# A change to a kernel

A Trainium2 kernel in Tile. Each change is traced through the code before it is run; then its result is given, and at the end why.

## The inputs

From the reference program:

~~~python
D_MODEL = 1024
BATCH = 1
SEQ = 512
DEPTH = 2
DEC_BATCH = 1
DEC_SEQ = 256
PAST_LEN = 128
HEAD_DIM = 64
A_WIDTH = D_MODEL // 2
A_HEADS = A_WIDTH // HEAD_DIM
B_WIDTH = D_MODEL - A_WIDTH
IN_AB = 3 * A_WIDTH + 3 * B_WIDTH
DILATED_BRANCHES = ((128, 1), (512, 4), (2048, 16))
CONV_WIDTH = 3
ROPE_THETA = 500000.0
ROPE_DIM = HEAD_DIM // 4
RWKV_HEAD = 64
RWKV_HEADS = D_MODEL // RWKV_HEAD
DECAY_LORA = 64
AAA_LORA = 64
GATE_LORA = 128
GN_EPS = 64e-5
N_MEM = 256
CA_HEADS = 4
CA_HEAD_DIM = D_MODEL // CA_HEADS
FF_RAW = -(-8 * D_MODEL // 3)
D_FF = -(-FF_RAW // 256) * 256
N_EVEN = (DEPTH + 1) // 2
N_ODD = DEPTH // 2
RMS_EPS = 1e-6
NEG_INF = -1e30
kernel_name = 'hybrid_dilated_conv_rwkv7_encoder'
~~~

The reference program's inputs, by name, type and shape:

~~~text
x_prompt: float32 [1, 512, 1024]
x_sample: float32 [1, 256, 1024]
mem_prompt: float32 [1, 256, 1024]
mem_sample: float32 [1, 256, 1024]
norm_mix: float32 [2, 1024]
norm_cross: float32 [2, 1024]
norm_mem: float32 [2, 1024]
norm_ffn: float32 [2, 1024]
norm_final: float32 [1024]
ab_w_in: float32 [1, 1024, 3072]
ab_w_out: float32 [1, 1024, 1024]
ab_conv: float32 [1, 3, 512]
rw_mu: float32 [1, 6, 1024]
rw_wr: float32 [1, 1024, 1024]
rw_wk: float32 [1, 1024, 1024]
rw_wv: float32 [1, 1024, 1024]
rw_wo: float32 [1, 1024, 1024]
rw_w0: float32 [1, 2, 1024]
rw_w1: float32 [1, 2, 1024, 64]
rw_w2: float32 [1, 2, 64, 1024]
rw_a0: float32 [1, 2, 1024]
rw_a1: float32 [1, 2, 1024, 64]
rw_a2: float32 [1, 2, 64, 1024]
rw_g1: float32 [1, 1024, 128]
rw_g2: float32 [1, 128, 1024]
rw_kk: float32 [1, 1024]
rw_ka: float32 [1, 1024]
rw_rk: float32 [1, 16, 64]
rw_lnx_w: float32 [1, 1024]
rw_lnx_b: float32 [1, 1024]
ca_wq: float32 [2, 1024, 1024]
ca_wkv: float32 [2, 1024, 2048]
ca_wo: float32 [2, 1024, 1024]
ffn_wgu: float32 [2, 1024, 5632]
ffn_wdown: float32 [2, 2816, 1024]
~~~

## The kernel

This version passes the check below. Parts that the changes do not touch are left out, as marked.

~~~python
from contextlib import ExitStack, contextmanager
import concourse.bass as bass
import concourse.tile as tile
from concourse import mybir
from concourse.masks import make_identity
F32 = mybir.dt.float32
F32R = mybir.dt.float32r
I32 = mybir.dt.int32
AF = mybir.ActivationFunctionType
OP = mybir.AluOpType
AX = mybir.AxisListType
PSUM = bass.MemoryType.PSUM
D = 1024
KT = 8
SP, SS = 512, 256
T = SP + SS
SEQS = ((0, SP), (SP, T))
# ... lines 18 to 20 left out
class Net:
# ... lines 22 to 26 left out
        self.tp = pool("tp", 2)
# ... lines 28 to 57 left out
    def consts(self):
        nc, a = self.nc, self.a
        self.ident = self.cst.tile([128, 128], F32, name="ident")
# ... lines 61 to 63 left out
        rows, self.col = [], {}
# ... lines 65 to 77 left out
        for t0 in range(0, n_rows, 128):
            n = min(128, n_rows - t0)
            stage = self.tp.tile([128, 128], F32, name="pstage", bufs=1)
            for i, rr in enumerate(rows):
# ... lines 82 to 88 left out
                flat = bass.AP(tensor=f.tensor, offset=f.offset + (lo - i) * 128, ap=[[128, hi - lo], [1, 128]])
                nc.sync.dma_start(stage[lo - t0:hi - t0, :], flat)
            ps = self.psm.tile([128, 128], F32, name="sm")
# ... lines 92 to 96 left out
    def load_x(self, srcs):
        nc = self.nc
        for src, (s0, s1) in zip(srcs, SEQS):
            for t0 in range(s0, s1, 128):
                st = self.ph.tile([128, D], F32, name="xstage", bufs=3)
                nc.sync.dma_start(st, src[t0 - s0:t0 - s0 + 128, :])
                for h in range(2):
                    ps = self.psm.tile([128, 4, 128], F32, name="sm")
# ... lines 105 to 125 left out
    def spread(self, y, n):
        nc = self.nc
        bc = self.big("bc").rearrange("p (t c) -> p t c", t=6)
        nc.vector.tensor_copy(bc[:, :n], y[:, :n].unsqueeze(2).to_broadcast([128, n, 128]))
        ps = self.pmm.tile([128, T], F32, name="mm")
# ... lines 131 to 137 left out
        ps = self.psm.tile([128, 8], F32, name="sm")
# ... lines 139 to 142 left out
    def split(self, src, g=None, n=T, tag="xs", bufs=16):
# ... lines 144 to 154 left out
    def norm_in(self, name, l):
        nc = self.nc
        out, acc = [], None
        for m in range(KT):
            out.append(self.split(self.x[m], self.p(name, l, m)))
            sq = self.big("sq")
# ... lines 161 to 186 left out
    def mm(self, ps, w, xs, start=True, stop=True, seqs=SEQS):
        nc = self.nc
        hi, lo = w
        n = len(xs)
        for k in range(n):
            xh, xl = xs[k]
            wh, wl = hi[:, k, :], lo[:, k, :]
            for s0, s1 in seqs:
                nc.tensor.matmul(ps[:, s0:s1], lhsT=wh, rhs=xh[:, s0:s1], start=start and k == 0, stop=False)
                nc.tensor.matmul(ps[:, s0:s1], lhsT=wh, rhs=xl[:, s0:s1], start=False, stop=False)
                nc.tensor.matmul(ps[:, s0:s1], lhsT=wl, rhs=xh[:, s0:s1], start=False, stop=stop and k == n - 1)
    def ffn(self, l):
# ... lines 199 to 201 left out
        for h0, h1 in ((0, 8), (8, 16), (16, 22)):
            hid = []
            for j in range(h0, h1, 2):
                wg = self.wcols(gu, 0, 8, j * 128, 256)
                wu = self.wcols(gu, 0, 8, DFF + j * 128, 256)
                for i in range(2):
                    pg = self.pmm.tile([128, T], F32, name="mm")
# ... lines 209 to 211 left out
                    th = self.big("th")
                    nc.scalar.activation(th, g, AF.Tanh, scale=0.5)
                    pu = self.pmm.tile([128, T], F32, name="mm")
# ... lines 215 to 219 left out
                    hid.append(self.split(u, tag="hid", bufs=16))
            for m, w in enumerate(self.wcols(dn, h0 * 128, h1 - h0, 0, D)):
                ps = self.pmm.tile([128, T], F32, name="mm")
                self.mm(ps, w, hid)
                nc.vector.tensor_add(self.x[m], self.x[m], ps)
    def mem_kv(self, l):
        nc, a = self.nc, self.a
        ss = self.tp.tile([128, 4], F32, name="mss")
        st = []
        for t in range(4):
            st.append(self.mst.tile([128, D], F32, name="mst", bufs=4))
            nc.sync.dma_start(st[t], a[("mem_prompt", "mem_sample")[t // 2]][(t % 2) * 128:(t % 2) * 128 + 128, :])
            sq = self.mst.tile([128, D], F32, name="msq", bufs=1)
            nc.scalar.activation(sq, st[t], AF.Square, accum_out=ss[:, t:t + 1])
        r = self.rsqrt(ss, 4, RMS_EPS, 1.0 / D)
        for t in range(4):
            nc.vector.tensor_scalar_mul(st[t], st[t], r[:, t:t + 1])
        ms = []
        for m in range(KT):
            ps = self.psm.tile([128, 512], F32, name="sm")
            for t in range(4):
                nc.tensor.transpose(ps[:, t * 128:(t + 1) * 128], st[t][:, m * 128:(m + 1) * 128], self.ident)
            ms.append(self.split(ps, self.p("norm_mem", l, m), 512))
        K = self.kv.tile([128, KT, 512], F32, name="K")
        V = self.kv.tile([128, 4, D], F32, name="V")
        for m, w in enumerate(self.wcols(a["ca_wkv"][l], 0, 8, 0, 2 * D)):
            ps = self.pmm.tile([128, T], F32, name="mm")
            self.mm(ps, w, ms, seqs=((0, 512),))
            if m < KT:
                nc.scalar.copy(K[:, m, :], ps[:, :512])
                continue
            m -= KT
            v = self.big("vT")[:, :512]
            nc.scalar.copy(v, ps[:, :512])
            p2 = self.psm.tile([128, 4, 128], F32, name="sm")
            for t in range(4):
                nc.tensor.transpose(p2[:, t, :], v[:, t * 128:(t + 1) * 128], self.ident)
            nc.vector.tensor_copy(V[:, :, m * 128:(m + 1) * 128], p2)
        return K, V
    def ca(self, l, kv):
# ... lines 260 to 263 left out
        for h in range(4):
            q = []
            for i in range(2):
                ps = self.pmm.tile([128, T], F32, name="mm")
                self.mm(ps, next(wq), xs)
                q.append(self.ph.tile([128, T], F32, name="q", bufs=3))
                nc.vector.tensor_mul(q[i], ps, rstd)
            pT = self.ph.tile([128, 2, T], F32, name="pT", bufs=1)
            for t2 in range(3):
                s = t2 // 2
                ps = self.psm.tile([128, 2, NMEM], F32, name="sm")
# ... lines 275 to 280 left out
                nc.vector.reduce_max(mx, ps, axis=AX.X, negate=True)
# ... lines 282 to 284 left out
                for i in range(2):
                    nc.scalar.activation(p[:, i], ps[:, i], AF.Exp, bias=mx[:, i:i + 1], scale=1.0 / 16,
# ... lines 287 to 290 left out
                p2 = self.psm.tile([128, 2, 2, 128], F32, name="sm")
                for i in range(2):
                    for f in range(2):
                        nc.tensor.transpose(p2[:, f, i, :], p[:, i, f * 128:(f + 1) * 128], self.ident)
                nc.scalar.copy(pT[:, :, t2 * 256:(t2 + 1) * 256], p2.rearrange("p f i t -> p f (i t)"))
            o = []
            for c in range(2):
                ps = self.pmm.tile([128, T], F32, name="mm")
                for s, (s0, s1) in enumerate(SEQS):
                    for f in range(2):
                        nc.tensor.matmul(ps[:, s0:s1], lhsT=V[:, 2 * s + f, (2 * h + c) * 128:(2 * h + c + 1) * 128],
                                         rhs=pT[:, f, s0:s1], start=f == 0, stop=f == 1)
                o.append(self.split(ps, tag="o", bufs=4))
            for m, w in enumerate(self.wcols(a["ca_wo"][l], h * 256, 2, 0, D)):
                ps = self.pmm.tile([128, T], F32, name="mm")
                self.mm(ps, w, o)
                nc.vector.tensor_add(self.x[m], self.x[m], ps)
    def mixer0_tables(self, pool):
# ... lines 309 to 312 left out
        for i in range(2):
            for s0, s1 in SEQS:
                nc.sync.dma_start(self.rot[i][:, s0:s1], a["rot"][i, :, :s1 - s0])
        self.cnt = pool.tile([128, NS], BF, name="cnt")
        self.mask = pool.tile([128, NS], BF, name="mask")
        ph = self.ph
# ... lines 319 to 322 left out
        g = ph.tile([128, NS], F32, name="g2")
        nc.gpsimd.iota(d, pattern=[[1, NS]], base=-384, channel_multiplier=-1)
        nc.vector.tensor_copy(df, d)
        for i, (win, dil) in enumerate(((128, 1), (512, 4), (2048, 16))):
            nc.vector.tensor_scalar(g, df, float(win // 2), None, op0=OP.is_le)
            nc.vector.tensor_scalar(f, df, float(-(win // 2)), None, op0=OP.is_ge)
            nc.vector.tensor_mul(f, f, g)
            if dil > 1:
                nc.vector.tensor_single_scalar(b, d, dil - 1, op=OP.bitwise_and)
                nc.vector.tensor_copy(g, b)
                nc.vector.tensor_scalar(g, g, 0.0, None, op0=OP.is_equal)
# ... lines 334 to 338 left out
        nc.vector.tensor_scalar(self.mask, self.cnt, 0.0, -1e30, op0=OP.is_equal, op1=OP.mult)
    def mixer0(self):
# ... lines 341 to 345 left out
        def proj(col, scale=1.0, tag="t", bufs=6):
            ps = self.pmm.tile([128, T], F32, name="mm")
            self.mm(ps, next(self.wcols(w_in, 0, 8, col, 128)), xs)
            z = self.big("z") if tag == "t" else self.ph.tile([128, T], F32, name="z", tag=tag, bufs=bufs)
            nc.vector.scalar_tensor_tensor(z, ps, scale, rstd, op0=OP.mult, op1=OP.mult)
# ... lines 351 to 358 left out
        for p in range(4):
# ... lines 360 to 363 left out
            for h in range(2):
                ps = self.psm.tile([128, 3, 128], F32, name="sm")
                for i in range(3):
                    nc.tensor.transpose(ps[:, i, :], v[:, (3 * h + i) * 128:(3 * h + i + 1) * 128], self.ident)
                nc.scalar.copy(V[:, 3 * h:3 * h + 3, :], ps)
            py = self.pmm.tile([128, T], F32, name="mm")
            for h in range(2):
                hs = slice(64 * h, 64 * h + 64)
                pts = [self.ph.tile([128, 4, 512], F32, name="pT0", bufs=1), self.ph.tile([128, 2, 256], F32, name="pT1", bufs=1)]
                for s, (s0, s1) in enumerate(SEQS):
                    n = s1 - s0
                    pT = pts[s]
                    for t in range(n // 128):
                        off = 384 - 128 * t
                        ps = self.psm.tile([128, 512], F32, name="sm")
                        nc.tensor.matmul(ps[:, :n], lhsT=q[hs, s0 + t * 128:s0 + t * 128 + 128], rhs=k[hs, s0:s1],
# ... lines 380 to 382 left out
                        nc.vector.tensor_tensor_reduce(e[:, :n], ps[:, :n], mask[:, off:off + n], -1.0, 3e38,
                                                       OP.add, OP.min, mx)
                        nc.scalar.activation(e[:, :n], e[:, :n], AF.Exp, bias=mx, scale=-1.0)
                        den = self.tp.tile([128, 1], F32, name="den0")
                        nc.vector.tensor_tensor_reduce(e[:, :n], e[:, :n], cnt[:, off:off + n], 1.0, 0.0,
                                                       OP.mult, OP.add, den)
                        nc.vector.reciprocal(den, den)
                        nc.vector.tensor_scalar_mul(e[:, :n], e[:, :n], den)
                        p2 = self.psm.tile([128, 4, 128], F32, name="sm")
                        for i in range(n // 128):
                            nc.tensor.transpose(p2[:, i, :], e[:, i * 128:(i + 1) * 128], self.ident)
                        nc.scalar.copy(pT[:, :, t * 128:(t + 1) * 128], p2[:, :n // 128])
                    for i in range(n // 128):
                        nc.tensor.matmul(py[hs, s0:s1], lhsT=V[:, s0 // 128 + i, hs], rhs=pT[:, i, :],
                                         start=i == 0, stop=i == n // 128 - 1)
            ya = self.split(py, tag="y", bufs=8)
            cg = proj(2048 + p * 128)
            h = proj(2560 + p * 128)
            U = self.ph.tile([128, T + 4], F32, name="U")
            yb = proj(1536 + p * 128)
            for i, (s0, s1) in enumerate(SEQS):
                o = 1 + 2 * i
                nc.gpsimd.memset(U[:, s0 + o - 1:s0 + o], 0.0)
                nc.gpsimd.memset(U[:, s1 + o:s1 + o + 1], 0.0)
                nc.vector.tensor_mul(U[:, s0 + o:s1 + o], cg[:, s0:s1], h[:, s0:s1])
                nc.vector.tensor_scalar_mul(h[:, s0:s1], U[:, s0 + o:s1 + o], self.cw(1, p))
                nc.vector.scalar_tensor_tensor(h[:, s0:s1], U[:, s0 + o - 1:s1 + o - 1], self.cw(0, p), h[:, s0:s1],
                                               op0=OP.mult, op1=OP.add)
                nc.vector.scalar_tensor_tensor(h[:, s0:s1], U[:, s0 + o + 1:s1 + o + 1], self.cw(2, p), h[:, s0:s1],
                                               op0=OP.mult, op1=OP.add)
            nc.vector.tensor_mul(h, h, yb)
            ybs = self.split(h, tag="y", bufs=8)
            wa = self.wcols(w_out, p * 128, 1, 0, D)
            wb = self.wcols(w_out, 512 + p * 128, 1, 0, D)
            for m in range(KT):
                ps = self.pmm.tile([128, T], F32, name="mm")
                self.mm(ps, next(wa), [ya], stop=False)
                self.mm(ps, next(wb), [ybs], start=False)
                nc.vector.tensor_add(self.x[m], self.x[m], ps)
    def cw(self, j, p):
        c = self.col["ab_conv"] + 4 * j + p
        return self.par[:, c:c + 1]
    def mixer1_tables(self, c):
# ... lines 426 to 447 stand in the diff
        k0 = self.col["rw_ka"]
        self.ka = c.tile([128, 2, 8], F32, name="ka2")
        nc.vector.tensor_scalar(self.ka[:, 0, :], self.par[:, k0:k0 + 8], 0.5, None, op0=OP.mult)
        nc.vector.tensor_scalar(self.ka[:, 1, :], self.par[:, k0:k0 + 8], -0.5, 1.0, op0=OP.mult, op1=OP.add)
        self.half = c.tile([128, 4, 8], F32, name="half")
        for i, nm in enumerate(("rw_w0", "rw_a0")):
            k0 = self.col[nm]
            nc.vector.tensor_scalar(self.half[:, 2 * i:2 * i + 2, :].rearrange("p a b -> p (a b)"),
                                    self.par[:, k0:k0 + 16], 0.5, None, op0=OP.mult)
    def mixer1_proj(self, dram, lora):
        nc, a = self.nc, self.a
        acc = None
        xsave = []
        for m in range(KT):
            sq = self.big("sq")
            xsave.append(dram.tile([128, T], F32, name=f"xsave{m}"))
            nc.sync.dma_start(xsave[m], self.x[m])
            if acc is None:
                acc = self.nrm.tile([128, T], F32, name="acc", bufs=1)
                nc.scalar.activation(acc, self.x[m], AF.Square)
            else:
                nc.scalar.activation(sq, self.x[m], AF.Square)
                nc.vector.tensor_add(acc, acc, sq)
        rstd = self.rstd(acc)
        xn = []
        for m in range(KT):
            z = self.ph.tile([128, T + 4], F32, name=f"xn{m}")
            xn.append(z)
            for i, (s0, s1) in enumerate(SEQS):
                o = 1 + 2 * i
                nc.gpsimd.memset(z[:, s0 + o - 1:s0 + o], 0.0)
                nc.gpsimd.memset(z[:, s1 + o:s1 + o + 1], 0.0)
                n = z[:, s0 + o:s1 + o]
                nc.vector.scalar_tensor_tensor(n, self.x[m][:, s0:s1], self.p("norm_mix", 1, m), rstd[:, s0:s1],
                                               op0=OP.mult, op1=OP.mult)
                xx = self.x[m][:, s0:s1]
                nc.gpsimd.tensor_add(xx, z[:, s0 + o - 1:s1 + o - 1], z[:, s0 + o + 1:s1 + o + 1])
                nc.vector.scalar_tensor_tensor(xx, xx, 0.5, n, op0=OP.mult, op1=OP.subtract)
        def mixed(i):
            out = []
            for m in range(KT):
                t = self.big("xi")
                for j, (s0, s1) in enumerate(SEQS):
                    o = 1 + 2 * j
                    nc.vector.scalar_tensor_tensor(t[:, s0:s1], self.x[m][:, s0:s1], self.p("rw_mu", i, m),
                                                   xn[m][:, s0 + o:s1 + o], op0=OP.mult, op1=OP.add)
                out.append(self.split(t))
            return out
        def first(w, i):
            raw = self.wp.tile([128, KT, 128], F32, name="wraw", bufs=2)
# ... lines 498 to 501 left out
                nc.sync.dma_start(raw, w.rearrange("(k p) c -> p k c", p=128))
            ps = self.pmm.tile([128, T], F32, name="mm")
            self.mm(ps, next(self.wsplit(raw, KT, 128, 128)), mixed(i))
            return ps
        L = [lora.tile([128, T], F32, name=f"l{n}") for n in "wag"]
        nc.scalar.activation(L[2], first(a["rw_g1"][0], 5), AF.Tanh, scale=0.5)
        nc.vector.tensor_scalar(L[2], L[2], 0.5, 0.5, op0=OP.mult, op1=OP.add)
        nc.scalar.activation(L[0], first(a["rw_w1"][0], 1), AF.Tanh)
        nc.scalar.copy(L[1], first(a["rw_a1"][0], 4))
        rkv = {}
        for n, i, w in (("v", 3, "rw_wv"), ("k", 2, "rw_wk"), ("r", 0, "rw_wr")):
            xs = mixed(i)
            for m, wc in enumerate(self.wcols(a[w][0], 0, 8, 0, D)):
                ps = self.pmm.tile([128, T], F32, name="mm")
                self.mm(ps, wc, xs)
                t = self.big("pt")
                nc.scalar.copy(t, ps)
                rkv[n, m] = dram.tile([128, T], F32, name=f"{n}{m}")
                nc.sync.dma_start(rkv[n, m], t)
# ... lines 521 to 527 stand in the diff
        w = self.tp.tile([128, 16], F32, name="rs_w")
        f = ps.rearrange("p t h -> p (t h)")
        if clamp is None:
            nc.vector.tensor_scalar(w[:, :12], f, scale, eps, op0=OP.mult, op1=OP.add)
        else:
# ... lines 533 to 660 stand in the diff
            tmp = ph.tile([128, 256], F32, name="lt2", bufs=1)
            yield
            for j in range(1, 31):
                n = 31 - j
                m = tmp[:, :n * j].rearrange("p (i c) -> p i c", c=j)
                nc.vector.tensor_mul(m, ln[:, j + 1:, j:j + 1].to_broadcast([128, n, j]), ln[:, j:j + 1, 0:j].to_broadcast([128, n, j]))
                nc.vector.tensor_add(ln[:, j + 1:, 0:j], ln[:, j + 1:, 0:j], m)
                if j % 2:
                    yield
            nc.vector.memset(ln.rearrange("p i j -> p (i j)")[:, 0:1024:33], 1.0)
            X1 = o["X1"] = ph.tile([128, 32, 32], F32, name="X1", bufs=1)
            nc.vector.transpose(XL.rearrange("p u i -> p i u"), ln)
# ... lines 673 to 802 stand in the diff
        weave(prep(0, st[0]))
        weave(inverse(0, st[0]))
# ... lines 805 to 811 stand in the diff
            weave(tail(p, st[p]), *more)
    def mixer1_out(self, xsave, zs):
        nc = self.nc
        z = []
        for m in range(KT):
            t = self.big("zt")
            nc.sync.dma_start(t, zs[m])
            z.append(self.split(t))
        for m in range(KT):
            nc.sync.dma_start(self.x[m], xsave[m])
        for m, w in enumerate(self.wcols(self.a["rw_wo"][0], 0, 8, 0, D)):
            ps = self.pmm.tile([128, T], F32, name="mm")
            self.mm(ps, w, z)
            nc.vector.tensor_add(self.x[m], self.x[m], ps)
    def mixer1(self):
# ... lines 827 to 832 stand in the diff
                    xsave, L, rkv = self.mixer1_proj(dram, lora)
# ... lines 834 to 842 stand in the diff
    def final_norm(self):
        nc = self.nc
        acc = self.nrm.tile([128, T], F32, name="acc", bufs=1)
        for m in range(KT):
            if m == 0:
                nc.scalar.activation(acc, self.x[m], AF.Square)
            else:
                sq = self.big("sq")
                nc.scalar.activation(sq, self.x[m], AF.Square)
                nc.vector.tensor_add(acc, acc, sq)
        rstd = self.rstd(acc)
        for m in range(KT):
            nc.vector.scalar_tensor_tensor(self.x[m], self.x[m], self.p("norm_final", 0, m), rstd, op0=OP.mult, op1=OP.mult)
    def store_x(self, outs):
        nc = self.nc
        for out, (s0, s1) in zip(outs, SEQS):
            for t0 in range(s0, s1, 128):
                st = self.ph.tile([128, D], F32, name="xstage", bufs=3)
                for h in range(2):
                    ps = self.psm.tile([128, 4, 128], F32, name="sm")
                    for i in range(4):
                        nc.tensor.transpose(ps[:, i, :], self.x[4 * h + i][:, t0:t0 + 128], self.ident)
                    nc.any.tensor_copy(st[:, h * 512:(h + 1) * 512], ps)
                nc.sync.dma_start(out[t0 - s0:t0 - s0 + 128, :], st)
def weave(*parts):
    parts = list(parts)
    while parts:
        parts = [g for g in parts if next(g, True) is None]
# ... lines 871 to 908 left out
def kernel(**inputs):
# ... lines 910 to 919 left out
    ys = [nc.dram_tensor(f"out_{i}_dram", (1, n, D), F32, kind="ExternalOutput").ap() for i, n in enumerate((SP, SS))]
# ... lines 921 to 924 left out
~~~

## The check

Each version is built for the chip and then run in the instruction-level simulator with its race detector on. The run must end, and the outputs must be finite and agree with the reference within bounds. A version can fail by a data race, a semaphore race, a deadlock, NaN or inf, wrong values, a read of memory that it has not written, or a refusal by the build. The simulator fills memory that was never written with NaN and refuses most reads of bytes that still belong to an earlier tile. Tile gives a tile its slot at its first write; tiles of one tag take their slots in the order in which the code first writes them, while other ready work may be reordered; a deadlock over slots is found when the kernel is built.

## Change 1, to the kernel above

~~~diff
--- before.py
+++ after.py
@@ -426,22 +426,26 @@
         nc = self.nc
         v = c.tile([128, 128], F32, name="cmp")
         nc.gpsimd.iota(v, pattern=[[1, 128]], base=0, channel_multiplier=-1, allow_small_or_imprecise_dtypes=True)
-        self.tri = c.tile([128, 2, 128], F32, name="tri")
+        tri = c.tile([128, 2, 128], F32, name="tri")
         for d in range(2):
             for r in range(2):
                 for q in range(2):
                     strict = q == d
-                    nc.vector.tensor_scalar(self.tri[64 * r:64 * r + 64, d, 64 * q:64 * q + 64],
+                    nc.vector.tensor_scalar(tri[64 * r:64 * r + 64, d, 64 * q:64 * q + 64],
                                             v[64 * r:64 * r + 64, 64 * q:64 * q + 64],
                                             float(64 * (q - r) + strict), None, op0=OP.is_ge)
         self.blk = c.tile([128, 128], F32, name="blk")
         nc.vector.memset(self.blk, 0.0)
         for h in range(2):
             nc.vector.memset(self.blk[64 * h:64 * h + 64, 64 * h:64 * h + 64], 1.0)
-        self.fold = c.tile([128, 64], F32, name="fold")
-        nc.vector.tensor_scalar(self.fold[64:128, :], v[64:128, 64:128], 0.0, None, op0=OP.is_equal)
-        nc.gpsimd.iota(v, pattern=[[1, 128]], base=0, channel_multiplier=1, allow_small_or_imprecise_dtypes=True)
-        nc.vector.tensor_scalar(self.fold[0:64, :], v[0:64, 0:64], 63.0, None, op0=OP.is_equal)
+        self.tri_a = c.tile([128, 2, 64], F32, name="tri_a")
+        self.tri_r = c.tile([128, 2, 64], F32, name="tri_r")
+        nc.vector.tensor_copy(self.tri_a[:, 0, :], tri[:, 0, 0:64])
+        nc.vector.tensor_copy(self.tri_a[:, 1, :], tri[:, 1, 64:128])
+        nc.vector.tensor_copy(self.tri_r[:, 0, :], tri[:, 0, 64:128])
+        nc.vector.tensor_copy(self.tri_r[:, 1, ::-1], tri[:, 1, 0:64])
+        self.eye2 = c.tile([128, 64], F32, name="eye2")
+        nc.vector.tensor_add(self.eye2, self.ident[:, 0:64], self.ident[:, 64:128])
         self.head0 = c.tile([128, 12, 64], mybir.dt.bfloat16, name="head0")
         nc.vector.memset(self.head0, 1.0)
         nc.vector.memset(self.head0[:, :, 0:1], 0.0)
@@ -521,7 +525,7 @@
         return xsave, L, rkv
     def head_rsqrt(self, sq, eps, scale, clamp=None):
         nc = self.nc
-        ps = self.psm.tile([128, 6, 2], F32, name="sm")
+        ps = self.pe.tile([128, 6, 2], F32, name="e")
         for t in range(6):
             nc.tensor.matmul(ps[:, t, :], lhsT=sq[:, t * 128:(t + 1) * 128], rhs=self.blk[:, 0:128:64],
                              start=True, stop=True)
@@ -533,128 +537,135 @@
             nc.vector.tensor_scalar(w[:, :12], f, clamp, None, op0=OP.max)
         y = self.rsqrt_of(w, 12)
         bc = self.big("bc2").rearrange("p (t h c) -> p t h c", t=6, h=2)
-        nc.vector.tensor_copy(bc, y[:, :12].rearrange("p (t h) -> p t h", h=2).unsqueeze(3).to_broadcast([128, 6, 2, 64]))
-        out = self.pmm.tile([128, T], F32, name="mm")
-        for t in range(6):
-            nc.tensor.transpose(out[:, t * 128:(t + 1) * 128], bc[:, t].rearrange("p h c -> p (h c)"), self.ident)
-        return out
-    def mixer1_scan(self, L, rkv, zs):
+        nc.gpsimd.tensor_copy(bc, y[:, :12].rearrange("p (t h) -> p t h", h=2).unsqueeze(3).to_broadcast([128, 6, 2, 64]))
+        for i in range(2):
+            out = self.pe.tile([128, 384], F32, name="e")
+            for t in range(3):
+                nc.tensor.transpose(out[:, t * 128:(t + 1) * 128], bc[:, 3 * i + t].rearrange("p h c -> p (h c)"), self.ident)
+            yield slice(384 * i, 384 * i + 384), out
+    def mixer1_scan(self, L, rkv, zs, bvs):
         nc, a, ph = self.nc, self.a, self.ph
         KAPPA = 0.6065306597126334
         NC_ = 12
-        self.bigs = ph, 8
+        self.bigs = ph, 7
         t6 = self.big
         c12 = lambda t: t.rearrange("p (c t) -> p c t", c=NC_)
         flat = lambda t: t.rearrange("p a t -> p (a t)")
         lohi = [slice(0, 64), slice(64, 128)]
+        halves = [slice(0, 384), slice(384, 768)]
         quart = lambda d, i: slice(64 * d + 32 * i, 64 * d + 32 * i + 32)
         steps = [(s, s + 4) if s < 8 else (s, s - 8) for s in range(NC_)]
-        X_ = [ph.tile([128, 24, 64], F32, name=f"Xinv{i}") for i in range(1)]
+        groups = [(8, 9), (10, 11), (0, 1), (2, 3), (4, 5), (6, 7)]
+        SA, SR = (1, 2), (3, 0)
+        X = ph.tile([128, 24, 64], F32, name="Xinv")
         XL = ph.tile([128, 32, 32], F32, name="XL")
         nc.vector.memset(XL, 0.0)
-        for X in X_:
-            nc.vector.memset(X, 0.0)
+        nc.vector.memset(X, 0.0)
+        bank = lambda: self.pe.tile([128, 512], F32, name="e")
+        def wide(lhsT, rhs):
+            for c in halves:
+                ps = self.pe.tile([128, 384], F32, name="e")
+                nc.tensor.matmul(ps, lhsT=lhsT, rhs=rhs[:, c], start=True, stop=True)
+                yield c, ps
         def prep(p, o):
             io = {}
-            for n in ("k", "r"):
+            for n in ("k", "r", "v"):
                 io[n] = ph.tile([128, T], F32, name="io" + n, bufs=1)
                 nc.sync.dma_start(io[n], rkv[n, p])
-            k, r = io["k"], io["r"]
-            v2 = ph.tile([128, NC_, 2, 64], F32, name="v2", bufs=2)
-            v = v2[:, :, 1, :]
-            nc.sync.dma_start(v, c12(rkv["v", p]))
-            w2 = ph.tile([128, 3, 128], F32, name="w2r", bufs=3)
+            k, r, v = io["k"], io["r"], io["v"]
+            w2 = ph.tile([128, 2, 128], F32, name="w2r", bufs=2)
             cs = slice(128 * p, 128 * p + 128)
             for i, n in enumerate(("rw_w2", "rw_a2")):
                 for d in range(2):
                     nc.sync.dma_start(w2[64 * d:64 * d + 64, i, :], a[n][0, d][:, cs])
-            nc.sync.dma_start(w2[:, 2, :], a["rw_g2"][0][:, cs])
             kk = t6("kk")
             nc.scalar.activation(kk, k, AF.Copy, scale=self.p("rw_kk", 0, p))
             sq = t6("kksq")
             nc.scalar.activation(sq, kk, AF.Square)
             yield
-            AR, BK = [], []
+            AR = ph.tile([128, NC_, 4, 64], F32, name="AR", bufs=2)
+            BK = []
             dec = ph.tile([128, 2, NC_], F32, name="dec", bufs=2)
-            o.update(AR=AR, BK=BK, dec=dec, v2=v2, w2=w2)
+            o.update(AR=AR, BK=BK, dec=dec)
             ks = None
             def second(i, d):
                 rows = lohi[d]
-                ps = self.pmm.tile([128, T], F32, name="mm")
-                for s0, s1 in SEQS:
-                    nc.tensor.matmul(ps[:, s0:s1], lhsT=w2[rows, i, :], rhs=L[i][rows, s0:s1], start=True, stop=True)
                 th = t6("th")
-                nc.scalar.activation(th[:, ::-1] if d else th, ps, AF.Tanh, scale=0.5, bias=self.half[:, 2 * i + d, p:p + 1])
+                for c, ps in wide(w2[rows, i, :], L[i][rows]):
+                    to = th[:, ::-1][:, c] if d else th[:, c]
+                    src = ps
+                    if d:
+                        to = th[:, T - c.stop:T - c.start][:, ::-1]
+                    nc.scalar.activation(to, src, AF.Tanh, scale=0.5, bias=self.half[:, 2 * i + d, p:p + 1])
                 return th
             for d in range(2):
                 rv = (lambda t: t[:, ::-1]) if d else (lambda t: t)
                 sg = second(0, d)
-                nc.vector.tensor_scalar(sg, sg, 0.5, 0.5, op0=OP.mult, op1=OP.add)
+                nc.scalar.activation(sg, sg, AF.Copy, scale=0.5, bias=0.5)
                 cu = t6("cu")
                 nc.vector.tensor_tensor_scan(cu, self.head0.rearrange("p c t -> p (c t)"), sg, 0.0, OP.mult, OP.add)
                 yield
-                E = ph.tile([128, NC_ * 65], F32, name="E", tag="t", bufs=8).rearrange("p (c t) -> p c t", c=NC_)
-                nc.vector.memset(E[:, :, 0:1], 1.0)
+                E = ph.tile([128, NC_ * 65], F32, name="E", tag="t", bufs=7).rearrange("p (c t) -> p c t", c=NC_)
+                nc.gpsimd.memset(E[:, :, 0:1], 1.0)
                 nc.scalar.activation(E[:, :, 1:65], c12(cu), AF.Exp, scale=-KAPPA)
-                Ei = t6("Ei")
+                Ei = cu
                 nc.scalar.activation(Ei, cu, AF.Exp, scale=KAPPA)
-                nc.vector.tensor_copy(dec[:, d, :], E[:, :, 64])
+                nc.gpsimd.tensor_copy(dec[:, d, :], E[:, :, 64])
                 if d == 0:
-                    rn = self.head_rsqrt(sq, 0.0, 1.0, 1e-24)
                     nkk = kk
-                    nc.vector.scalar_tensor_tensor(nkk, kk, -1.0, rn, op0=OP.mult, op1=OP.mult)
-                yield
-                ar = ph.tile([128, NC_, 2, 64], F32, name=f"ar{d}", bufs=2)
+                    for c, rn in self.head_rsqrt(sq, 0.0, 1.0, 1e-24):
+                        nc.vector.scalar_tensor_tensor(nkk[:, c], kk[:, c], -1.0, rn, op0=OP.mult, op1=OP.mult)
+                yield
                 bk = ph.tile([128, NC_, 2, 64], F32, name=f"bk{d}", bufs=2)
-                nc.gpsimd.tensor_mul(ar[:, :, d, :], c12(rv(nkk)), E[:, :, 0:64])
-                nc.gpsimd.tensor_mul(ar[:, :, 1 - d, :], c12(rv(r)), E[:, :, 1:65])
+                for c0, c1, s0 in ((4, 12, 0), (0, 4, 8)) if d else ((0, 12, 0),):
+                    n = slice(s0, s0 + c1 - c0)
+                    nc.gpsimd.tensor_mul(AR[:, n, SA[d], :], c12(rv(nkk))[:, c0:c1], E[:, c0:c1, 0:64])
+                    to = AR[:, n, SR[d], :]
+                    nc.gpsimd.tensor_mul(to[:, :, ::-1] if d else to, c12(rv(r))[:, c0:c1], E[:, c0:c1, 1:65])
                 th = second(1, d)
                 yield
                 ka = t6("kka")
                 nc.vector.scalar_tensor_tensor(ka, th, 1.0, rv(nkk), op0=OP.add, op1=OP.mult)
                 nc.vector.scalar_tensor_tensor(bk[:, :, d, :], c12(ka), -0.5, c12(Ei), op0=OP.mult, op1=OP.mult)
                 nc.scalar.activation(th, th, AF.Identity, scale=self.ka[:, 0, p:p + 1], bias=self.ka[:, 1, p:p + 1])
-                nc.vector.tensor_mul(th, th, rv(k))
+                yield
+                nc.gpsimd.tensor_mul(th, th, rv(k))
                 nc.vector.tensor_mul(bk[:, :, 1 - d, :], c12(th), c12(Ei))
                 if d == 0:
                     ks = th
                 else:
                     nc.gpsimd.tensor_add(ks, ks, th[:, ::-1])
-                AR.append(ar)
                 BK.append(bk)
                 yield
             nc.gpsimd.tensor_mul(ks, ks, r)
             rk = self.tp.tile([128, 128], F32, name="rk")
             nc.vector.tensor_scalar_mul(rk, self.blk, self.p("rw_rk", 0, p))
-            ps = self.pmm.tile([128, T], F32, name="mm")
-            for s0, s1 in SEQS:
-                nc.tensor.matmul(ps[:, s0:s1], lhsT=rk, rhs=ks[:, s0:s1], start=True, stop=True)
-            bv = ph.tile([128, T], F32, name="bv", bufs=3)
-            nc.vector.tensor_mul(c12(bv), c12(ps), v)
-            o["bv"] = bv
+            bv = t6("bv")
+            for c, ps in wide(rk, ks):
+                nc.vector.tensor_mul(bv[:, c], ps, v[:, c])
+            nc.sync.dma_start(bvs[p], bv)
             yield
-            o["G"] = G = ph.tile([128, NC_, 2, 2, 128], F32, name="G", bufs=2)
-            for s, cd in enumerate(steps):
-                for h in range(2):
-                    ps = self.pg.tile([128, 2, 128], F32, name="pg")
+        def within(o, g, slot, tri, out):
+            for h in range(2):
+                ps = self.pg.tile([128, 2, 2, 64], F32, name=f"g{h}")
+                for j, s in enumerate(g):
                     for d in range(2):
-                        nc.tensor.matmul(ps[:, d, :], lhsT=flat(BK[d][lohi[h], cd[d]]), rhs=flat(AR[d][lohi[h], cd[d]]),
+                        c = steps[s][d]
+                        nc.tensor.matmul(ps[:, j, d, :], lhsT=flat(o["BK"][d][lohi[h], c]), rhs=o["AR"][lohi[h], s, slot[d], :],
                                          start=True, stop=True)
-                    nc.vector.tensor_mul(G[:, s, h], ps, self.tri)
-                if s % 2:
-                    yield
-            for q in range(4):
-                d, f = q // 2, (q % 2) * 32
-                qs = slice(32 * q, 32 * q + 32)
-                nc.scalar.copy(XL[qs, 0:24, :].rearrange("p (s h) i -> p s h i", h=2),
-                               G[qs, :, :, d, 64 * d + f:64 * d + f + 32])
-            nc.scalar.copy(v2[:, 0:8, 0, :], v[:, 0:8, :][:, ::-1, ::-1])
-            nc.scalar.copy(v2[:, 8:12, 0, :], v[:, 8:12, :][:, ::-1, ::-1])
-            for d in range(2):
-                nc.gpsimd.tensor_mul(BK[d].rearrange("p c a t -> p c (a t)"), BK[d].rearrange("p c a t -> p c (a t)"),
-                                     dec[:, d, :].unsqueeze(2).to_broadcast([128, NC_, 128]))
-            yield
+                nc.vector.tensor_mul(out[:, :, h], ps, tri.unsqueeze(1).to_broadcast([128, 2, 2, 64]))
         def inverse(p, o):
+            o["Ga"] = []
+            for i, g in enumerate(groups):
+                ga = ph.tile([128, 2, 2, 2, 64], F32, name="Ga", bufs=8)
+                within(o, g, SA, self.tri_a, ga)
+                o["Ga"].append(ga)
+                for q in range(4):
+                    d, f = q // 2, (q % 2) * 32
+                    qs = slice(32 * q, 32 * q + 32)
+                    nc.scalar.copy(XL[qs, 4 * i:4 * i + 4, :].rearrange("p (s h) i -> p s h i", h=2),
+                                   ga[qs, :, :, d, f:f + 32])
+                yield
             ln = ph.tile([128, 32, 32], F32, name="lane", bufs=1)
             o["ln"] = ln
             nc.vector.transpose(ln, XL.rearrange("p u i -> p i u"))
@@ -673,130 +684,161 @@
             nc.vector.transpose(X1.rearrange("p u j -> p j u"), ln.rearrange("p i j -> p j i"))
             yield
         def merge(p, o):
-            ln, X1, G = o["ln"], o["X1"], o["G"]
-            X = o["X"] = X_[0]
+            ln, X1, Ga = o["ln"], o["X1"], o["Ga"]
             for q in range(4):
                 qs, f = slice(32 * q, 32 * q + 32), (q % 2) * 32
-                nc.vector.tensor_copy(X[qs, :, f:f + 32], XL[qs, 0:24, :])
+                nc.scalar.copy(X[qs, :, f:f + 32], XL[qs, 0:24, :])
             Y = ln[:, 0:24, :]
-            ps = self.pmm.tile([128, 24, 32], F32, name="mm")
-            for s in range(NC_):
+            for hf in range(2):
+                ps = self.pe.tile([128, 12, 32], F32, name="e")
+                for u in range(12):
+                    i, j, h = 3 * hf + u // 4, u // 2 % 2, u % 2
+                    for d in range(2):
+                        nc.tensor.matmul(ps[quart(d, 1), u, :], lhsT=Ga[i][quart(d, 0), j, h, d, 32:64],
+                                         rhs=X1[quart(d, 0), 12 * hf + u, :], start=True, stop=True,
+                                         tile_position=(64 * d, 64 * d + 32))
                 for d in range(2):
-                    for h in range(2):
-                        nc.tensor.matmul(ps[quart(d, 1), 2 * s + h, :], lhsT=G[quart(d, 0), s, h, d, quart(d, 1)],
-                                         rhs=X1[quart(d, 0), 2 * s + h, :], start=True, stop=True,
-                                         tile_position=(64 * d, 64 * d + 32))
-            for d in range(2):
-                nc.scalar.copy(Y[quart(d, 1)], ps[quart(d, 1)])
-            yield
-            ps = self.pmm.tile([128, 24, 32], F32, name="mm")
-            for s in range(NC_):
+                    nc.scalar.copy(Y[quart(d, 1), 12 * hf:12 * hf + 12], ps[quart(d, 1)])
+                yield
+            for hf in range(2):
+                ps = self.pe.tile([128, 12, 32], F32, name="e")
+                for u in range(12):
+                    for d in range(2):
+                        nc.tensor.matmul(ps[quart(d, 0), u, :], lhsT=Y[quart(d, 1), 12 * hf + u, :],
+                                         rhs=XL[quart(d, 1), 12 * hf + u, :], start=True, stop=True,
+                                         tile_position=(64 * d + 32, 64 * d))
                 for d in range(2):
-                    for h in range(2):
-                        nc.tensor.matmul(ps[quart(d, 0), 2 * s + h, :], lhsT=Y[quart(d, 1), 2 * s + h, :],
-                                         rhs=XL[quart(d, 1), 2 * s + h, :], start=True, stop=True,
-                                         tile_position=(64 * d + 32, 64 * d))
-            for d in range(2):
-                nc.scalar.copy(X[quart(d, 0), :, 32:64], ps[quart(d, 0)])
-            yield
-        def chain(p, o):
-            G, X, AR, BK, dec, v2 = o["G"], o["X"], o["AR"], o["BK"], o["dec"], o["v2"]
-            yt = o["yt"] = ph.tile([128, NC_, 128], F32, name="yt", bufs=1)
-            order = [(q, i) for i in range(8) for q in ((0, 1) if i < 4 else (0,))]
-            st = [None, None]
-            def mm(o, lhsT, rhs, start=False):
-                nc.tensor.matmul(o, lhsT=lhsT, rhs=rhs, start=start, stop=False, skip_group_check=True)
-            def ahead(q, i):
-                s = i + 8 * q
-                cd = steps[s]
-                last = i == (7, 3)[q]
-                bt = None
-                if not last:
-                    ps = self.psm.tile([128, 2, 128], F32, name="sm")
+                    nc.scalar.copy(X[quart(d, 0), 12 * hf:12 * hf + 12, 32:64], ps[quart(d, 0)])
+                yield
+        def scan(p, o):
+            AR, BK, dec, Ga = o["AR"], o["BK"], o["dec"], o["Ga"]
+            v2 = ph.tile([128, NC_, 2, 64], F32, name="v2", bufs=1)
+            v = v2[:, :, 1, :]
+            nc.sync.dma_start(v, c12(rkv["v", p]))
+            nc.scalar.copy(v2[:, 0:8, 0, :], v[:, 0:8, :][:, ::-1, ::-1])
+            nc.scalar.copy(v2[:, 8:12, 0, :], v[:, 8:12, :][:, ::-1, ::-1])
+            y = o["y"] = t6("y")
+            S0 = None
+            ybank = None
+            for i, g in enumerate(groups):
+                ga = Ga[i]
+                s0 = g[0]
+                first, lastg = s0 in (0, 8), s0 in (6, 10)
+                gr = ph.tile([128, 2, 2, 2, 64], F32, name="Gr", bufs=3)
+                within(o, g, SR, self.tri_r, gr)
+                uv = ph.tile([128, 2, 2, 128], F32, name="uv", bufs=3)
+                ps = self.pe.tile([128, 2, 128], F32, name="e")
+                for j, s in enumerate(g):
+                    nc.tensor.transpose(ps[:, j, :], flat(v2[:, s]), self.ident)
+                for d in range(2):
+                    nc.scalar.copy(uv[lohi[1 - d], :, d, :], ps[lohi[1 - d]])
+                bt = ph.tile([128, 2, 2, 128], F32, name="BT", bufs=2)
+                ps = self.pe.tile([128, 2, 2, 128], F32, name="e")
+                for j, s in enumerate(g):
                     for d in range(2):
-                        nc.tensor.transpose(ps[:, d, :], flat(BK[d][:, cd[d]]), self.ident)
-                    bt = ph.tile([128, 2, 128], F32, name="BT", bufs=4)
-                    nc.scalar.copy(bt, ps)
-                uv = ph.tile([128, 2, 128], F32, name="UV", bufs=4)
-                ps = self.psm.tile([128, 128], F32, name="sm")
-                nc.tensor.transpose(ps, flat(v2[:, s]), self.ident)
-                for d in range(2):
-                    nc.scalar.copy(uv[lohi[1 - d], d, :], ps[lohi[1 - d], :])
-                return bt, uv
-            nxt = ahead(*order[0])
-            for n, (q, i) in enumerate(order):
-                s = i + 8 * q
-                cd = steps[s]
-                bt, uv = nxt
-                if n + 1 < len(order):
-                    nxt = ahead(*order[n + 1])
-                yield
-                last = i == (7, 3)[q]
-                S0 = st[q]
-                C = self.pc.tile([128, 512], F32, name="C")
-                P = C[:, 0:256].rearrange("p (d v) -> p d v", d=2)
-                U = C[:, 256:384]
-                Sp = C[:, 384:512].rearrange("p (d v) -> p d v", d=2)
-                for d in range(2):
-                    for h in range(2):
-                        mm(P[lohi[d], d, lohi[h]], G[lohi[1 - d], s, h, d, lohi[d]], uv[lohi[1 - d], d, lohi[h]], h == 0)
-                if S0 is not None:
-                    for d in range(2):
-                        mm(P[:, d, :], flat(AR[d][:, cd[d]]), S0[:, d, :])
-                R = ph.tile([128, 128], F32, name="R", bufs=3)
-                nc.scalar.copy(R[lohi[0]], P[lohi[0], 0, :])
-                nc.vector.tensor_copy(R[lohi[1]], P[lohi[1], 1, :])
-                for d in range(2):
-                    for h in range(2):
-                        mm(U[lohi[d], lohi[h]], X[lohi[d], 2 * s + h, :], R[lohi[d], lohi[h]])
-                nc.scalar.copy(uv[lohi[0], 0, :], U[lohi[0]])
-                nc.vector.tensor_copy(uv[lohi[1], 1, :], U[lohi[1]])
-                if not last:
+                        nc.tensor.transpose(ps[:, j, d, :], flat(BK[d][:, steps[s][d]]), self.ident)
+                nc.scalar.copy(bt, ps)
+                yield
+                ps = self.pe.tile([128, 2, 2, 128], F32, name="e")
+                for j, s in enumerate(g):
+                    nc.tensor.transpose(ps[:, j, 0, :], flat(AR[:, s, 1:3]), self.ident)
+                for j in range(2):
                     for h in range(2):
                         for d in range(2):
-                            mm(Sp[lohi[h], d, :], bt[:, d, lohi[h]], uv[:, d, lohi[h]])
-                    S1 = ph.tile([128, 2, 128], F32, name="S", bufs=4)
-                    if S0 is None:
-                        nc.gpsimd.memset(S1, 0.0)
+                            nc.tensor.matmul(ps[lohi[d], j, 1, lohi[h]], lhsT=ga[lohi[1 - d], j, h, d, :],
+                                             rhs=uv[lohi[1 - d], j, d, lohi[h]], start=True, stop=True)
+                ra = ph.tile([128, 2, 2, 128], F32, name="RA", bufs=2)
+                nc.scalar.copy(ra, ps)
+                yield
+                ps = self.pe.tile([128, 2, 2, 128], F32, name="e")
+                for j in range(2):
+                    for h in range(2):
+                        for d in range(2):
+                            nc.tensor.matmul(ps[lohi[d], j, :, lohi[h]], lhsT=X[lohi[d], 4 * i + 2 * j + h, :],
+                                             rhs=ra[lohi[d], j, :, lohi[h]], start=True, stop=True)
+                xa = ph.tile([128, 2, 128], F32, name="Xa", bufs=2)
+                nc.scalar.copy(xa, ps[:, :, 0, :])
+                for d in range(2):
+                    nc.vector.tensor_copy(uv[lohi[d], :, d, :], ps[lohi[d], :, 1, :])
+                yield
+                tq = []
+                for d in range(2):
+                    ps = self.pe.tile([128, 2, 2, 64], F32, name="e")
+                    for j in range(2):
                         for h in range(2):
-                            nc.vector.tensor_copy(S1[lohi[h], :, lohi[h]], Sp[lohi[h]])
+                            nc.tensor.matmul(ps[lohi[h], 0, j, :], lhsT=xa[lohi[d], j, lohi[h]], rhs=bt[lohi[d], j, d, lohi[h]],
+                                             start=True, stop=True)
+                            nc.tensor.matmul(ps[lohi[h], 1, j, :], lhsT=xa[lohi[d], j, lohi[h]], rhs=gr[lohi[d], j, h, d, :],
+                                             start=True, stop=True)
+                    t = ph.tile([128, 2, 2, 64], F32, name="TQ", bufs=4)
+                    nc.vector.tensor_add(t[:, 0], ps[:, 0], self.eye2.unsqueeze(1).to_broadcast([128, 2, 64]))
+                    nc.vector.tensor_add(t[:, 1], ps[:, 1], AR[:, s0:s0 + 2, SR[d], :])
+                    tq.append(t)
+                yield
+                z = self.pz.tile([128, 2, 2, 64], F32, name="z")
+                if ybank is None:
+                    ybank = self.py.tile([128, 512], F32, name="y")
+                    ynew = [True, True]
+                base = 8 if s0 >= 8 else 0
+                for j, s in enumerate(g):
+                    end = lastg and j == 1
+                    if not end:
+                        for d in range(2):
+                            for h in range(2):
+                                nc.tensor.matmul(z[lohi[h], j, d, :], lhsT=bt[:, j, d, lohi[h]], rhs=uv[:, j, d, lohi[h]],
+                                                 start=j == 0 and d == 0, stop=False, skip_group_check=True)
+                    for d in range(2):
+                        n = s if d == 0 else 11 - steps[s][1]
+                        cols = slice(64 * (n - base), 64 * (n - base) + 64)
+                        for h in range(2):
+                            nc.tensor.matmul(ybank[lohi[h], cols], lhsT=uv[:, j, d, lohi[h]], rhs=gr[:, j, h, d, :],
+                                             start=ynew[h], stop=False, skip_group_check=True)
+                            ynew[h] = False
+                for j, s in enumerate(g):
+                    end = lastg and j == 1
+                    if first and j == 0:
+                        S0 = None
+                    if S0 is not None:
+                        if not end:
+                            for d in range(2):
+                                for h in range(2):
+                                    nc.tensor.matmul(z[lohi[h], j, d, :], lhsT=tq[d][lohi[h], 0, j, :], rhs=S0[lohi[h], d, :],
+                                                     start=False, stop=False, skip_group_check=True)
+                        for d in range(2):
+                            n = s if d == 0 else 11 - steps[s][1]
+                            cols = slice(64 * (n - base), 64 * (n - base) + 64)
+                            for h in range(2):
+                                nc.tensor.matmul(ybank[lohi[h], cols], lhsT=S0[lohi[h], d, :], rhs=tq[d][lohi[h], 1, j, :],
+                                                 start=False, stop=False, skip_group_check=True)
+                    if not end:
+                        S0 = ph.tile([128, 2, 64], F32, name="S", bufs=4)
+                        nc.scalar.activation(S0[:, 0, :], z[:, j, 0, :], AF.Copy, scale=dec[:, 0, steps[s][0]:steps[s][0] + 1])
+                        nc.vector.tensor_scalar_mul(S0[:, 1, :], z[:, j, 1, :], dec[:, 1, steps[s][1]:steps[s][1] + 1])
+                    yield
+                if lastg:
+                    if base:
+                        nc.scalar.copy(y[:, 512:768], ybank[:, 0:256])
                     else:
-                        for d in range(2):
-                            nc.gpsimd.tensor_mul(S1[:, d, :], S0[:, d, :], dec[:, d, cd[d]:cd[d] + 1].to_broadcast([128, 128]))
-                        for h in range(2):
-                            nc.vector.tensor_add(S1[lohi[h], :, lohi[h]], S1[lohi[h], :, lohi[h]], Sp[lohi[h]])
-                    st[q] = S1
-                for d in range(2):
-                    for h in range(2):
-                        mm(P[lohi[1 - d], d, lohi[h]], G[:, s, h, d, lohi[1 - d]], uv[:, d, lohi[h]])
-                for d in range(2):
-                    nat = cd[0] if d == 0 else 11 - cd[1]
-                    nc.scalar.copy(yt[lohi[1 - d], nat, :], P[lohi[1 - d], d, :])
-                yield
+                        nc.scalar.copy(y[:, 0:512], ybank)
+                    ybank = None
         def tail(p, o):
-            yt, w2, bv = o["yt"], o["w2"], o["bv"]
-            ps = self.pmm.tile([128, T], F32, name="mm")
-            for c in range(NC_):
-                nc.tensor.matmul(ps[:, 64 * c:64 * c + 64], lhsT=yt[:, c, :], rhs=self.fold, start=True, stop=True)
-            y = t6("y")
-            nc.scalar.copy(y, ps)
-            yield
-            ps = self.pmm.tile([128, T], F32, name="mm")
-            for s0, s1 in SEQS:
-                nc.tensor.matmul(ps[:, s0:s1], lhsT=self.blk, rhs=y[:, s0:s1], start=True, stop=True)
-            nc.vector.scalar_tensor_tensor(y, ps, -1.0 / 64, y, op0=OP.mult, op1=OP.add)
+            y = o["y"]
+            bv = t6("bv2")
+            nc.sync.dma_start(bv, bvs[p])
+            g2 = ph.tile([128, 128], F32, name="g2", bufs=2)
+            nc.sync.dma_start(g2, a["rw_g2"][0][:, 128 * p:128 * p + 128])
+            for c, ps in wide(self.blk, y):
+                nc.vector.scalar_tensor_tensor(y[:, c], ps, -1.0 / 64, y[:, c], op0=OP.mult, op1=OP.add)
             sq = t6("ysq")
             nc.scalar.activation(sq, y, AF.Square)
             yield
-            rn = self.head_rsqrt(sq, 64e-5, 1.0 / 64)
-            nc.vector.tensor_mul(y, y, rn)
+            for c, rn in self.head_rsqrt(sq, 64e-5, 1.0 / 64):
+                nc.vector.tensor_mul(y[:, c], y[:, c], rn)
             nc.scalar.activation(y, y, AF.Identity, scale=self.p("rw_lnx_w", 0, p), bias=self.p("rw_lnx_b", 0, p))
             nc.gpsimd.tensor_add(y, y, bv)
             yield
-            ps = self.pmm.tile([128, T], F32, name="mm")
-            for s0, s1 in SEQS:
-                nc.tensor.matmul(ps[:, s0:s1], lhsT=w2[:, 2, :], rhs=L[2][:, s0:s1], start=True, stop=True)
-            nc.vector.tensor_mul(y, y, ps)
+            for c, ps in wide(g2, L[2]):
+                nc.vector.tensor_mul(y[:, c], y[:, c], ps)
             nc.sync.dma_start(zs[p], y)
             yield
         st = [{} for _ in range(KT)]
@@ -805,7 +847,7 @@
         weave(merge(0, st[0]), prep(1, st[1]))
         for p in range(KT):
             more = [inverse(p + 1, st[p + 1])] if p + 1 < KT else []
-            weave(chain(p, st[p]), *more)
+            weave(scan(p, st[p]), *more)
             more = [merge(p + 1, st[p + 1])] if p + 1 < KT else []
             if p + 2 < KT:
                 more.append(prep(p + 2, st[p + 2]))
@@ -827,6 +869,7 @@
         tc = self.tc
         with tc.tile_pool(name="spill", bufs=1, space=bass.MemoryType.DRAM) as dram:
             zs = [dram.tile([128, T], F32, name=f"zs{m}") for m in range(KT)]
+            bvs = [dram.tile([128, T], F32, name=f"bvs{m}") for m in range(KT)]
             with tc.tile_pool(name="lora", bufs=1) as lora:
                 self.mixer1_tables(lora)
                 with self.dense(), self.phase():
@@ -834,9 +877,9 @@
                 self.close_x()
                 with ExitStack() as c:
                     pool = lambda name, bufs: c.enter_context(tc.tile_pool(name=name, bufs=bufs, space=PSUM, reuse_waits="tile"))
-                    self.pmm, self.psm, self.pc, self.pg = pool("pw", 1), pool("ps2", 1), pool("pc", 3), pool("pgp", 2)
+                    self.pe, self.pg, self.pz, self.py = pool("pe", 4), pool("pgp", 1), pool("pz", 1), pool("py", 1)
                     with self.phase():
-                        self.mixer1_scan(L, rkv, zs)
+                        self.mixer1_scan(L, rkv, zs, bvs)
                 self.open_x()
             with self.dense():
                 self.mixer1_out(xsave, zs)
~~~

### Trace

1. The hunks in order.
- Tables: `tri` becomes local; `tri_a`, `tri_r` [128,2,64] and `eye2` are new; `fold` goes.
- `head_rsqrt`: PSUM from pool `pe`, tag "e"; the broadcast moves to GpSimd; yields two [128,384] halves.
- `prep`: tag "t" drops from 8 to 7 slots; `wide` helper; one `AR` [128,12,4,64]; `bv` spills to `bvs`; G and the dec scaling of BK go.
- `within`, `inverse`: `Ga` (bufs=8) and the `XL` writes move into `inverse`.
- `merge`: two PSUM halves [128,12,32].
- `scan` replaces `chain`: tags v2, t, Gr, uv, BT, RA, Xa, TQ, S; PSUM `e`, `g0`, `g1`, `z`, `y`.
- `tail`: reloads `bv`, loads `g2`, uses `wide`.
- `mixer1`: pools pe 4, pgp 1, pz 1, py 1.

2. PSUM space: `e` 4 banks, `g0` and `g1` one each, `z` 1, `y` 1, total 8 of 8. The largest `e` tile [128,2,2,128] fp32 is 2048 bytes, one bank. The SBUF total cannot be formed, since other pools are left out.

3. Operands. The moved GpSimd ops read `y` from `rsqrt_of` (left out), `E`, `th`, `k`; the printed ones are SBUF tiles. Each VectorE op has at most one PSUM input: `rn`, `ps` or `z`. In `uv[lohi[1-d], :, d, :]` and `uv[lohi[d], :, d, :]` both halves get written before the full-partition reads. `AR` slots: SA=(1,2), SR=(3,0) cover 0 to 3, and n covers 0:12 for d=0, 0:8 and 8:12 for d=1, so all are written.

4. Step indices. For d=1, c0=4..12 goes to n=0..8, matching steps[s][1]=s+4; c=0..4 goes to 8..12, matching s-8. `XL` index 4i+2j+h equals 12hf+u with i=3hf+u//4, and `X[..., 4*i+2*j+h]` uses the same index. In `ybank`, s=8,d=1 gives n=11, column block 3; s=0,d=1 gives n=7. Both stay within the copied ranges. The reversed `tri_r[:, 1, ::-1]` matches the reversed `to[:, :, ::-1]`.

5. Do `Ga` slots lock? `scan(p)` holds six, two are free. `inverse(p+1)` writes ga0, ga1 in rounds 1 and 2; ga2, written in round 3, needs the slot of old Ga[0], whose last reader is the round-2 `ga` matmul of group 0. Ga3 (round 4) needs old Ga[1], read in round 8 of `scan`; scan has 6 yields per group. So the VectorE write of ga3 is delayed. Its `g0` PSUM tile stays live until that write, and `g0` has one slot. The `within` of `scan` group 1 (round 7) writes a later `g0` tile, which by tag order waits for that release.

6. Does that close a cycle? Old Ga[1] is released by the `ra` matmuls of group 1, which read `ga` and `uv` and write an `e` tile. These need the group-1 `uv`, from `v2` and an `e` tile, not `gr`. In code order the `e` tiles up to that point are: group 0 (uv, bt, ra, xa, tq0, tq1), group 1 (uv, bt, ra). None depends on group-1 `gr`, and `inverse` takes no `e` tile. Old Ga[1] frees, ga3 completes, group-1 `gr` proceeds. No cycle here.

7. Next trip: ga4 (round 5) needs old Ga[2]. Order of `g0` first writes: scan g0 (r1), inverse 0 (r1), 1 (r2), 2 (r3), 3 (r4), 4 (r5), 5 (r6), scan group 1 (r7). So group-1 `gr` waits for inverse 4 and inverse 5 to release `g0`; the close of step 6 covered only ga3. Slots: ga0, ga1 take the two free ones, ga2 to ga5 need four releases of old Ga: [0], [1], [2], [3], or any others.

8. Can old Ga[2] be released without group-1 `gr`? It needs the group-2 `ra` matmuls into an `e` tile. Order of `e` tiles: G1: uv, bt, ra, xa, tq0, tq1; G2: uv, bt, ra. The tile G1.tq0 is first written by `matmul(ps[lohi[h], 0, j, :], lhsT=xa..., rhs=bt...)`, which needs no `gr`, but it is released only after `tensor_add(t[:, 1], ps[:, 1], ...)`, which needs `rhs=gr[...]`. G1.tq0 and tq1 then hold two of four slots. G2.uv and G2.bt take the other two. G2.uv drains into a `uv` tile: bufs=3, G0, G1, G2 fit. G2.bt drains into BT, bufs=2: G0's BT is released once group 0 ends (its `gr` came first), so it fits. G2.ra gets a slot, its matmuls read Ga[2]; that slot frees, and ga4 completes.

9. Ga5 needs a fourth release, old Ga[3], through the group-3 `ra` matmuls. Order continues: G2.ra drains into RA (bufs=2, free). G2.xa needs `ra`, `X`; drains into Xa (bufs=2: G1's Xa is held pending `gr`, G0's is free) and into `uv`. G2.tq0 and G2.tq1 are first written next; their first matmul needs `xa`, `bt` only. They cannot release without group-2 `gr`, which is behind group-1 `gr` in `g0`. Now all four `e` slots hold G1.tq0, G1.tq1, G2.tq0, G2.tq1. G3.uv must come after them by tag order and finds no slot.

10. Is another release available? Old Ga[4] and Ga[5] need still later `e` tiles. New ga0 to ga4 are read by `merge(p+1)`, whose `e` tiles follow all of `scan(p)`. The `uv` tag also blocks: G1 and G2 `uv` tiles are held by `ybank` matmuls needing `gr`, leaving one for G3, which would suffice, so `e` is the binding tag. The cycle: ga5 write waits for Ga[3]; Ga[3] waits for G3.ra; G3's `e` tiles wait for G1.tq0; G1.tq0 waits for group-1 `gr`; that waits for `g0`, held by inverse 5's tile, whose reader `tensor_mul(out[:, :, h], ps, ...)` is the first write of ga5. The count: 8 slots hold ga0 to ga4 and old Ga[3], [4], [5].

11. First occurrence: `weave(scan(0), inverse(1))`, as `inverse(0)` alone fills six of eight slots and `merge(0)` releases none. The middle trips repeat it; p=7 has no `inverse`.

12. Remaining places. Row tiles into one bank: the `ra`, `xa` and `merge` matmuls with different d write one `e` bank from different row tiles, but into different quadrants (`lohi[d]`, `quart`). The Trainium skill, "PSUM — Partial Sum Buffer", measures the collision for one bank and quadrant, while the guide it quotes forbids the same bank, so this is a possible conflict at run time. Accumulation: `z` uses `start=j == 0 and d == 0` once per h, on separate quadrants, and later columns overwrite on cleared bits; `ybank` does the same through `ynew[h]`.

13. Weighing. The slot cycle of steps 9 to 11 follows from tag order and counts on every schedule and is found when the kernel is built. A space or operand refusal in left-out parts could precede it but is not shown; the bank conflict comes only at run time. The forecast is a deadlock over `Ga`, `g0` and `e` slots.

Verdict before the run: it deadlocks (chance of passing: 7 in 100).

### Result

The version deadlocked.

~~~text
DeadlockException: Deadlock detected!
Tile v2_13167 (needed by I-13168, InstDMACopy from kernel.py::717) is waiting for a slot of tag 'v2' (without tag= or offset=, a tile's tag is its name) of pool 'ph' (bufs=1); all of that tag's slots are held by v2_12035.
Tile g2_15131 (needed by I-15132, InstDMACopy from kernel.py::829) is waiting for a slot of tag 'g2' (without tag= or offset=, a tile's tag is its name) of pool 'ph' (bufs=2); all of that tag's slots are held by g2_12867, g2_13999.
Tile w2r_15178 (needed by I-15179, InstDMACopy from kernel.py::580) is waiting for a slot of tag 'w2r' (without tag= or offset=, a tile's tag is its name) of pool 'ph' (bufs=2); all of that tag's slots are held by w2r_12914, w2r_14046.
Tile iok_14040 (needed by I-14041, InstDMACopy from kernel.py::574) is waiting for a slot of tag 'iok' (without tag= or offset=, a tile's tag is its name) of pool 'ph' (bufs=1); all of that tag's slots are held by iok_12908.
Tile ior_14042 (needed by I-14043, InstDMACopy from kernel.py::574) is waiting for a slot of tag 'ior' (without tag= or offset=, a tile's tag is its name) of pool 'ph' (bufs=1); all of that tag's slots are held by ior_12910.
Tile rk_15421 (needed by I-15422, InstTensorScalarPtr from kernel.py::642) is waiting for a slot of tag 'rk' (without tag= or offset=, a tile's tag is its name) of pool 'tp' (bufs=2); all of that tag's slots are held by rk_13157, rk_14289.
Tile iov_14044 (needed by I-14045, InstDMACopy from kernel.py::574) is waiting for a slot of tag 'iov' (without tag= or offset=, a tile's tag is its name) of pool 'ph' (bufs=1); all of that tag's slots are held by iov_12912.
Tile Ga_12233 (needed by I-12239, InstTensorTensor from kernel.py::656) is waiting for a slot of tag 'Ga' (without tag= or offset=, a tile's tag is its name) of pool 'ph' (bufs=8); all of that tag's slots are held by Ga_11674, Ga_11691, Ga_11708, Ga_12066, Ga_12096, Ga_12126, Ga_12167, Ga_12205.
[cut]
~~~

## Trying a fix

Steps 9 to 11 found this. `Ga_12233` is the sixth new tile. Of its holders, `Ga_11674`, `Ga_11691`, `Ga_11708` are old Ga[3] to Ga[5]; the five from `Ga_12066` to `Ga_12205` are new. `bufs=8` set it off; twelve slots hold both sixes. The message is cut.

~~~diff
--- before.py
+++ after.py
@@ -658,5 +658,5 @@
             o["Ga"] = []
             for i, g in enumerate(groups):
-                ga = ph.tile([128, 2, 2, 2, 64], F32, name="Ga", bufs=8)
+                ga = ph.tile([128, 2, 2, 2, 64], F32, name="Ga", bufs=12)
                 within(o, g, SA, self.tri_a, ga)
                 o["Ga"].append(ga)
~~~

With six old and six new tiles resident, no `Ga` write waits for a slot that the `scan` it is woven with holds; `g0` drains, group-1 `gr` proceeds and the `e` tiles follow. The other printed tags stay within their counts in code order. Four more slots of 2048 bytes add 8 KiB per partition, while the printed tiles of the change free about 40 KiB, so space likely holds. Wrong values or a race that the deadlock hid remain the main risk. Chance of passing: 82 in 100.

The patched version passed the check.

The pass confirms that the check's deadlock goes once `Ga` has 12 slots, and that the space and the outputs hold; the patched version was not run on a chip. It does not show separately what part the `g0` and `e` tiles played. The patch cures the fault for the check, adds no order and gives up 8 KiB per partition. More `yield` lines between the `Ga` writes of `inverse` are another place, untested.

## Why change 1 failed

Tile's slot rule, stated with the check, decides the case: a slot is given at the first write, and tiles of one tag are first written in code order. Before the change `prep` wrote `G` with `bufs=2`, one tile a trip, and `prep(p + 2)` came after `chain(p)`. The `inverse` woven with `chain` wrote no `G` and took no PSUM tile.

On a chip. The build stops while the instructions are being ordered, so no program exists and nothing reaches a chip.

The trace in hindsight. The forecast was right. Steps 7 to 10 decided it: step 10's count of slots is the one that the message shows. Step 10's "The `uv` tag also blocks" is false: two of three slots are held and one is free, as the same sentence concedes. Step 6's "group-1 `gr` proceeds" is also false: that `gr` still queues on `g0` behind the tiles of inverse groups 4 and 5, as step 7 corrects. Step 11's "The middle trips repeat it" was not reached by the failing build. Steps 2 (SBUF total) and 3 (`rsqrt_of`) rested on left-out lines; the patched version's pass settles that no space or operand refusal was hidden there. The waits on `g0` and `e` are not shown in the cut message; they are read from the code. The row-tile matmuls of step 12 stand unchanged in the patched version; its simulator pass settles nothing about them on hardware.

To carry over. When a change keeps a list of same-tag tiles alive into a later stage and weaves that stage with the producer of the next list, count both lists against `bufs`. For any shortfall, check that the releasing reads do not wait, directly or through other tiles, behind the producer's tiles on a tag that both stages share.
